# A change to a kernel

A Trainium2 kernel in raw Bass. Each change is traced through the code before it is run; then its result is given, and at the end why.

## The inputs

From the reference program:

~~~python
D_MODEL = 2048
BATCH = 1
SEQ = 256
DEPTH = 1
CHUNK = 64
Q_BLOCK = 128
HEAD_DIM = 128
N_HEADS = 4
BRANCH_W = N_HEADS * HEAD_DIM
N_BRANCH = 3
LEFT_CHUNKS = 8
BAND = (LEFT_CHUNKS + 1) * CHUNK
MAX_REL = 128
N_REL = 2 * MAX_REL + 1
QKVG_COLS = N_BRANCH * 4 * BRANCH_W
IN_COLS = QKVG_COLS + N_HEADS + N_BRANCH * D_MODEL
EPS = 1e-6
NEG = -1e30
CTX_LEN = 256
GRID_W = 64
N_DIR = 2
MIX_WIDTH = D_MODEL
GLA_HEADS = 4
GLA_WIDTH = MIX_WIDTH // 2
GLA_DV = GLA_WIDTH // GLA_HEADS
GLA_DK = GLA_DV // 2
GLA_LR = 16
GLA_NORMALIZER = 16.0
MLSTM_HEADS = 4
MLSTM_WIDTH = MIX_WIDTH - GLA_WIDTH
MLSTM_DV = MLSTM_WIDTH // MLSTM_HEADS
MLSTM_DK = MLSTM_DV // 2
D_FF = 128 * ((8 * D_MODEL // 3 + 127) // 128)
CONV_K = 3
PROJ_SIZES = (GLA_HEADS * GLA_DK, GLA_HEADS * GLA_DK, GLA_WIDTH, GLA_WIDTH, GLA_LR,
              MLSTM_HEADS * MLSTM_DK, MLSTM_HEADS * MLSTM_DK, MLSTM_WIDTH, MLSTM_WIDTH,
              N_DIR * 2 * MLSTM_HEADS)
PROJ_WIDTH = sum(PROJ_SIZES)
def setup_inputs(seed=0):
    out = dict(first_inputs(seed))
    for name, value in second_inputs(seed + 1).items():
        if name != "x":
            out[name + "_2"] = value
    return out
def setup_inputs(seed=0):
    import zlib
    import numpy as np
    out = dict(_drawn_inputs(seed))
    spreads = {}
    factors = {'norm_g': 5.242,
     'b_f': 51.096,
     'b_gate': 8.0,
     'qk_norm_g': 8.0,
     'b_mod_2': 18.256,
     'gla_g_norm_2': 26.152,
     'mlstm_g_norm_2': 200.0,
     'conv_b_2': 64.0,
     'ctx_2': 4.028,
     'c_ctx_2': 3.323,
     'g_norm1_2': 6.475,
     'g_norm2_2': 8.0,
     'gla_w_lr_2': 3.074,
     'gla_b_lr_2': 8.0}
    for name, (base, spread) in spreads.items():
        noise = np.random.default_rng([zlib.crc32(name.encode()), seed]).standard_normal(out[name].shape)
        drawn = base * np.exp(spread * noise) if base else spread * noise
        out[name] = __import__('jax').numpy.asarray(drawn.astype(out[name].dtype))
    for name, factor in factors.items():
        out[name] = (out[name] * factor).astype(out[name].dtype)
    return out
~~~

## The kernel

This version passes the check below. Parts that the changes do not touch are left out, as marked.

~~~python
import concourse.bass as bass
from concourse import mybir
import numpy as np
F32 = mybir.dt.float32
F32R = mybir.dt.float32r
I32 = mybir.dt.int32
ROOT_BITS = 0x5F3759DF
ALU = mybir.AluOpType
ACT = mybir.ActivationFunctionType
AX_X = mybir.AxisListType.X
P = 128
T = 256
RT = T // P
D = 2048
KC = D // P
NBLK = 512
UK = 2
SLOTS = 4
BU = KC // UK
HD = 128
HEADS = 4
BW = HEADS * HD
NBR = 3
# ... lines 24 to 30 left out
GDV = 256
NORMALIZER = 16.0
DC = D // NBLK
U_QKVG = 0
UPU = BW // P // UK
PAIR = BU + UPU
U_GATE0 = U_QKVG + 12 * BU
U_UP0 = U_GATE0 + DC * BU
U_PAIRS = U_UP0 + DC * UPU
# ... lines 40 to 48 left out
B_GATE0, B_UP0, B_PAIRS, B_OUT, B_CTX, B_X, B_OUT2, B_FFN, B_DOWN = 12, 16, 20, 36, 40, 46, 58, 62, 84
def constants():
    t = np.arange(P)
    row, col = t[:, None], t[None, :]
# ... lines 53 to 75 left out
    order, at, parts = {}, 0, []
# ... lines 77 to 82 left out
def level_constants():
    t = np.arange(P)
    row, col = t[:, None], t[None, :]
# ... lines 86 to 105 left out
CTX_COLS = (MK, MV, MV + NBLK, GK, GV, GV + NBLK)
X_COLS = (MQ, MK, MV, MV + NBLK, GQ, GK, GV, GV + NBLK, MO, MO + NBLK, GG, GG + NBLK)
# ... lines 108 to 134 stand in the diff
    def __call__(self, ins):
        self.n += 1
        ins.then_inc(self.sem, 1)
        self.eng.wait_ge(self.sem, self.n + self.off)
    def iteration(self, first, i):
        self.n, self.off = first, i
def build(nc, a):
    base = (nc.sbuf_base + 31) // 32 * 32
    def at(name, shape, dtype, kb):
        return nc.alloc_sbuf_tensor_at(name, shape, dtype, offset=base + int(kb * KB))
# ... lines 145 to 147 left out
    a_hi = at("a_hi", [P, KC, T], F32R, 48)
    a_lo = at("a_lo", [P, KC, T], F32R, 64)
    cst = at("cst", [P, CONST.shape[1]], F32, 80)
    cs = at("cs", [P, KC, 32], F32, 93.5)
    mrow = at("mrow", [P, NBLK], F32, 95.5)
    mraw = at("mraw", [P, SLOTS, UK, NBLK], F32, 97.5)
    x_sb = at("x_sb", [P, RT, D], F32, 113.5)
    xn = at("xn", [P, RT, D], F32, 113.5)
    diag = at("diag", [P, RT, P], F32, 204.5)
    br = [at(f"br{i}", [P, RT, 4 * BW], F32, 129.5 + 16 * i) for i in range(2)]
    ys_hi = at("ys_hi", [P, NBR * HEADS, T], F32R, 161.5)
# ... lines 159 to 164 stand in the diff
    qkgT = at("qkgT", [P, 3, T], F32, 195.5)
    probs = at("probs", [P, RT, T], F32, 198.5)
# ... lines 167 to 175 left out
    vec = at("vec", [P, 160], F32, 207)
    merged = br[0]
# ... lines 178 to 182 left out
    mvr = at("mvr", [P, 2, P], F32, 153.5)
# ... lines 184 to 212 left out
    masked = at("masked", [P, 4, P], F32, 185.5)
    ek = at("ek", [P, 2, 4, P], F32, 197.5)
# ... lines 215 to 221 stand in the diff
    ub = at("ub", [P, 2, RT, NBLK], F32, 183.5)
    gp = at("gp", [P, 2, 6, 66], F32, 191.5)
# ... lines 224 to 227 left out
    cwr = at("cwr", [P, 4, P], F32, 202.5)
    x2_sb = at("x2_sb", [P, RT, D], F32, 48)
# ... lines 230 to 236 stand in the diff
    gemm_ps = nc.alloc_psum_tensor("gemm_ps", [P, 2, RT, NBLK], F32)
    ps = nc.alloc_psum_tensor("ps", [P, 4, NBLK], F32)
    pA, pB, pC, pD = (ps[:, i] for i in range(4))
    ident = C("ident")
    x1_d = nc.dram_tensor("x1_d", [T, D], F32, kind="Internal").ap().rearrange("(r p) d -> p r d", p=P)
    x2_d = nc.dram_tensor("x2_d", [T, D], F32, kind="Internal").ap().rearrange("(r p) d -> p r d", p=P)
    mod_d = nc.dram_tensor("mod_d", [4, 2, MODC], F32, kind="Internal").ap()
# ... lines 244 to 246 left out
    def S(name):
        if name not in sems:
            sems[name] = nc.alloc_semaphore(name)
        return sems[name]
    raw_in = [S(f"raw_in{i}") for i in range(SLOTS)]
# ... lines 252 to 257 stand in the diff
    evac_act, evac_dve = S("evac_act"), S("evac_dve")
    w_in = a["w_in"].rearrange("o (j p) c -> p (o j) c", p=P)
    w_up = a["w_up"].rearrange("o n (j p) c -> p (o n j) c", p=P)
    w_out = a["w_out"].rearrange("o (j p) c -> p (o j) c", p=P)
    w_mod = a["w_mod_2"].rearrange("o (j p) c -> p (o j) c", p=P)
# ... lines 263 to 267 left out
    QKVG_COLS = NBR * 4 * BW
    GATE0 = QKVG_COLS + HEADS
    with nc.Block() as block:
        @block.sync
        def _(sp):
            def unit(q, slot, src):
                if not (isinstance(q, int) and q == 0):
                    sp.wait_ge(lo_done, 4 * q + slot + 1 - SLOTS)
                sp.dma_start(raw[:, slot, 0:src.shape[1], 0:src.shape[2]], src).then_inc(raw_in[slot], 16)
            def mod_unit(m, i):
# ... lines 278 to 283 stand in the diff
                    unit(q + s // SLOTS, s % SLOTS, w[:, row + UK * i:row + UK * i + UK, bass.ds(col, NBLK)])
                    if mod:
                        mod(i)
            def fetches(block):
# ... lines 288 to 293 stand in the diff
                sp.dma_start(vrows[16 * i:16 * i + 16, :], a[name].rearrange("o (j p) -> (o j) p", p=P)).then_inc(S("vec_in"), 16)
            sp.dma_start(vrows[48:52, :], a["qk_norm_g"].rearrange("o g p -> (o g) p")).then_inc(S("vec_in"), 16)
            sp.dma_start(vrows[52:54, :], a["gla_g_norm_2"].rearrange("o (j p) -> (o j) p", p=P)).then_inc(S("vec_in"), 16)
            sp.dma_start(vrows[54:56, :], a["mlstm_g_norm_2"].rearrange("o (j p) -> (o j) p", p=P)).then_inc(S("vec_in"), 16)
            sp.dma_start(vrows[56:72, :], a["c_2"].rearrange("o (j p) -> (o j) p", p=P)).then_inc(S("vec_in"), 16)
            sp.dma_start(vrows[72:88, :], a["c_ctx_2"].rearrange("(j p) -> j p", p=P)).then_inc(S("vec_in"), 16)
            sp.dma_start(rrows[0:HEADS, 0:2 * MAX_REL + 1], a["rel_bias"].rearrange("o h m -> (o h) m")).then_inc(S("vec_in"), 16)
            for rt in range(RT):
                sp.dma_start(x_sb[:, rt], xv[:, rt]).then_inc(S(f"x_in{rt}"), 16)
            units(w_in, 0, 0, count=SLOTS)
            sp.dma_start(cst[:, P:], a["const"][:, P:]).then_inc(S("const_in"), 16)
            for i in range(SLOTS, BU):
                unit(i // SLOTS, i % SLOTS, w_in[:, UK * i:UK * i + UK, 0:NBLK])
            sp.dma_start(fl[:, 0, 0:HEADS], a["b_f"][0].partition_broadcast(P)).then_inc(S("wf_in"), 16)
# ... lines 308 to 314 left out
            sp.wait_ge(S("rel_out"), 16)
            diagonals = bass.AP(tensor=ext_d.tensor, offset=1, ap=[[1, P], [384, HEADS], [1, T]])
            sp.dma_start(relb[:], diagonals).then_inc(S("rel_in"), 16)
            for b in range(2, 12):
                units(w_in, 2 * b, b * NBLK, mod=fetches(b))
            bg = a["b_gate"]
            for g in range(DC):
                if g:
                    sp.wait_ge(used, U_GATE0 + BU * (g - 1) + 1)
                sp.dma_start(brow[:, :], bg[:, g * NBLK:(g + 1) * NBLK]).then_inc(brow_in, 16)
                b = 12 + g
                units(w_in, 2 * b, GATE0 + g * NBLK, mod=fetches(b))
# ... lines 327 to 343 stand in the diff
                units(w_in2, U_CTX // SLOTS + 2 * i, col, mod=fetches(B_CTX + i))
            for i, col in enumerate(X_COLS):
                units(w_in2, U_X // SLOTS + 2 * i, col, mod=fetches(B_X + i))
            for c in range(DC):
                for i in range(BU):
                    row = UK * ((i + BU // 2) % BU)
                    unit(U_OUT2 // SLOTS + 2 * c + i // SLOTS, i % SLOTS, w_out2[:, row:row + UK, c * NBLK:(c + 1) * NBLK])
            def ffn_units(q, f, n):
                for i in range(BU):
                    slot = i % SLOTS
                    sp.wait_ge(lo_done, 4 * q + i + 1 - SLOTS)
# ... lines 355 to 367 left out
            for n in range(4):
                sp.wait_ge(S("out_done"), n + 1)
                rt, cols = n // 2, slice(n % 2 * D // 2, (n % 2 + 1) * D // 2)
                sp.dma_start(out_v[:, rt, cols], x2_sb[:, rt, cols]).then_inc(S("out_in"), 16)
# ... lines 372 to 384 stand in the diff
                for v in range(2):
                    for g in range(4):
                        at_row = 64 * v + 16 * g
                        pool.dma_start(mvr[at_row:at_row + 16, r], mod_d[g, r, v * D:(v + 1) * D].rearrange("(j p) -> j p", p=P)).then_inc(S("mvr_in"), 16)
            pool.dma_start(mvb[:, :], a["b_mod_2"][0, 0:2 * D].rearrange("(j p) -> j p", p=P)).then_inc(S("mvr_in"), 16)
            pool.wait_ge(S("tr_ps"), TR("merged"))
            pool.dma_start(ctx_sb[:], a["ctx_2"].rearrange("o (r p) d -> p (o r) d", p=P)).then_inc(S("ctx_in"), 16)
            pool.dma_start(wsm[:, :, 0:LR], w_in2[:, :, GLR:GLR + LR]).then_inc(S("wsm_in"), 16)
            pool.dma_start(wsm[:, :, LR:2 * LR], w_in2[:, :, MG:MG + LR]).then_inc(S("wsm_in"), 16)
# ... lines 394 to 415 stand in the diff
            for t in range(4):
# ... lines 417 to 419 left out
            pool.wait_ge(evac_dve, 20)
            pool.dma_start(x2_d, xres[:]).then_inc(S("x2_out"), 16)
            pool.wait_ge(S("x2_out"), 16)
            pool.wait_ge(used, U_DOWN)
# ... lines 424 to 431 stand in the diff
            def arrived(q, ffn):
                if isinstance(q, int):
                    return 16 * (q + 1 + min(max(q + 1 - U_FFN // SLOTS, 0), (U_DOWN - U_FFN) // SLOTS))
                return 16 * (q + 1 + q + 1 - U_FFN // SLOTS) if ffn else 16 * (q + 1)
            def split(q, slot, ffn=False):
                act.wait_ge(raw_in[slot], arrived(q, ffn))
                if not (isinstance(q, int) and q == 0):
                    act.wait_ge(used, 4 * q + slot + 1 - SLOTS)
                act.activation(w_hi[:, slot], raw[:, slot], ACT.Copy).then_inc(hi_done, 1)
            def splits(q, lo, hi, ffn=False):
                for i in range(lo, hi):
                    split(q + i // SLOTS, i % SLOTS, ffn)
# ... lines 444 to 447 left out
            def head(r, h, i):
                hh = HEADS * r + h
                src = br[r % 2]
# ... lines 451 to 457 left out
                if i == (6 if r < 2 else 5):
                    if r < 2:
                        act.wait_ge(S("h_mx"), 4 * r + h + 1)
                        for rt in range(RT):
                            n = P * (rt + 1)
                            ins = act.activation(probs[:, rt, 0:n], pC[:, rt * T:rt * T + n], ACT.Exp,
                                                 bias=stat[:, 16 + rt:17 + rt], accum_out=stat[:, 20 + rt:21 + rt])
# ... lines 465 to 733 left out
        def _(dve):
# ... lines 735 to 738 left out
            def splits(q, lo, hi):
                for i in range(lo, hi):
                    split(q + i // SLOTS, i % SLOTS)
# ... lines 742 to 784 left out
            def head(r, h, i):
# ... lines 786 to 821 left out
                        dve.tensor_tensor(zwork[:, 1], zwork[:, 1], C("strict"), ALU.mult).then_inc(S("h_p"), 1)
# ... lines 823 to 825 left out
                if i == 9:
# ... lines 827 to 829 left out
                    dve.tensor_tensor(yT[:, :], pB[:, 0:T], qkgT[:, 2], ALU.mult).then_inc(S("h_y"), 1)
                    dve.wait_ge(S("h_yhi"), hh + 1)
                    dve.tensor_tensor(ys_lo[:, hh], yT[:, :], ys_hi[:, hh].bitcast(F32), ALU.subtract).then_inc(S("h_ylo"), 1)
                    if hh < 2 * HEADS - 1:
                        normed(hh + 1)
            def mod_copy(m):
                dve.wait_ge(mod_used, BU * (m + 1))
# ... lines 837 to 842 stand in the diff
            N = 2 * MAX_REL + 1
            dve.tensor_copy(rel_ext[:, 0:N], rrows[0:HEADS, 0:N])
            dve.tensor_copy(rel_ext[:, N:384], rrows[0:HEADS, N - 1:N].to_broadcast([HEADS, 384 - N])).then_inc(S("rel_ext"), 1)
            dve.wait_ge(S("n_vecT"), 1)
            me(dve.tensor_copy(vec[:, 0:52], pC[:, 0:52]))
            dve.tensor_copy(vec[:, 56:60], pC[:, 52:56])
            dve.memset(cs[:], 0.0).then_inc(S("cs_zero"), 1)
# ... lines 850 to 855 left out
            def forget_gates(B, i):
# ... lines 857 to 859 left out
                if (B, i) == (2, 5):
                    dve.wait_ge(S("f_ps"), 1)
                    dve.tensor_tensor(fl[:, 1:3, 0:HEADS], pC[:, T:T + 64].rearrange("p (r h) -> p r h", r=RT)[:, :, 0:HEADS],
                                      fl[:, 0:1, 0:HEADS].to_broadcast([P, RT, HEADS]), ALU.add).then_inc(S("f_val"), 1)
# ... lines 864 to 870 left out
            for seg in range(4):
                for b in range(4):
                    B = 4 * seg + b
                    for i in range(2, 10):
                        if B == 0:
# ... lines 876 to 883 stand in the diff
                            forget_gates(B, i)
            for c in range(DC):
                splits(U_UP0 // SLOTS, UPU * c + 2, UPU * c + 4)
                dve.wait_ge(used, U_UP0 + UPU * (c + 1))
# ... lines 888 to 911 stand in the diff
                me(dve.scalar_tensor_tensor(out=s, in0=s, scalar=1.0, in1=g, op0=ALU.add, op1=ALU.mult))
            def modulation_vectors():
                dve.wait_ge(S("mv_ps"), 1)
                for r in range(2):
                    mod_vectors(pC[:, r * P:(r + 1) * P], 60 + 32 * r, vec[:, 16:32], pC[:, 2 * P:2 * P + 32])
# ... lines 917 to 922 left out
            for c in range(DC):
                for i in range(2, 10):
                    if c == 0:
# ... lines 926 to 933 stand in the diff
                    if c == 2 and i == 7:
                        modulation_vectors()
                    if c == DC - 1:
                        turned("ctx", i - 2, vec[:, 108:124], vec[:, 92:108])
                        turned_rest("ctx", i - 2)
                dve.wait_ge(used, U_OUT + BU * (c + 1))
# ... lines 940 to 942 left out
                dve.tensor_tensor(xs, gemm_ps[:, c % 2], xs, ALU.add).then_inc(evac_dve, 1)
# ... lines 944 to 949 left out
                dve.wait_ge(S("sm_in"), n + 1)
# ... lines 951 to 958 stand in the diff
                    if cb == 1 and i == 3:
                        small_parts(0)
                    if cb == 1 and i == 5:
                        small_sums(0)
                    if cb == 2 and i == 4:
# ... lines 964 to 1096 left out
            def gated(g):
                cols = slice(g * GDV, (g + 1) * GDV)
# ... lines 1099 to 1118 left out
            def gla_mask(k):
# ... lines 1120 to 1126 left out
                dve.tensor_tensor(masked[:], pC.rearrange("p (l t) -> p l t", l=4), lpair[:, d, 4 * j:4 * j + 4],
                                  ALU.mult).then_inc(S("g_masked"), 1)
# ... lines 1129 to 1131 left out
                ins = dve.tensor_reduce(sc[:, j], masked[:].rearrange("p l t -> p t l"), AX_X, ALU.add)
                if j:
                    me(ins)
                    ins = dve.tensor_tensor(sc[:, 0], sc[:, 0], sc[:, 1], ALU.add)
                ins.then_inc(S("g_mask"), 1)
# ... lines 1137 to 1144 stand in the diff
                    if c == 0:
                        turned("y", i - 2, vec[:, 0:16])
                        turned_rest("y", i - 2)
                    splits(U_OUT2 // SLOTS + 2 * c, i, i + 1)
                    if c == 0:
# ... lines 1150 to 1156 stand in the diff
                    dve.wait_ge(S("xres_in2"), 16)
                dve.wait_ge(used, U_OUT2 + BU * (c + 1))
                cols = slice(c * NBLK, (c + 1) * NBLK)
# ... lines 1160 to 1162 left out
                dve.tensor_tensor(xres[:, :, cols], xres[:, :, cols], sg[:], ALU.add).then_inc(evac_dve, 1)
# ... lines 1164 to 1190 left out
            def ffn_block(b, par, start=2, finish=2):
                for i in range(2, 10):
                    first = isinstance(b, int) and b == 0
# ... lines 1194 to 1202 left out
            first = me.n
# ... lines 1204 to 1216 left out
            for c in range(DC):
# ... lines 1218 to 1222 left out
                cols = slice(c * NBLK, (c + 1) * NBLK)
# ... lines 1224 to 1229 left out
            for rt in range(RT):
                for half in range(2):
                    cols = slice(half * D // 2, (half + 1) * D // 2)
# ... lines 1233 to 1235 left out
        def _(pe):
            def product(u0, slot0, bank, hi, lo, units, chunk0=0, opened=False, after=None, chunks=None, n=NBLK,
                        halfway=None, turning=None, turned=None,
                        turning_next=None):
                if turning:
                    turned = turning[0]
                    turn(*turning, 0)
                    turn(*turning, 1)
                chunks = chunks or units * UK
                for i in range(units):
                    slot = (slot0 + i) % SLOTS
                    if turned:
                        pe.wait_ge(S("tr_lo"), BU * tr_use[turned] + i + 1)
                    pe.wait_ge(lo_done, u0 + i + 1)
                    for kk in range(UK):
                        k = UK * i + kk
                        if k >= chunks:
                            continue
                        for rt in range(RT):
                            tok = slice(rt * P, (rt + 1) * P)
                            for part, (x, w) in enumerate(((hi, w_hi), (hi, w_lo), (lo, w_hi))):
                                mm = pe.matmul(gemm_ps[:, bank, rt, 0:n], x[:, chunk0 + k, tok], w[:, slot, kk, 0:n],
                                               start=(k == 0 and part == 0 and not opened),
                                               stop=(k == chunks - 1 and part == 2))
                        if halfway and kk == 0:
                            halfway(i)
                    mm.then_inc(used, 1)
                    if turning and i + 2 < BU:
                        turn(*turning, i + 2)
                    if turning_next:
                        turn(*turning_next, i)
                    if after:
                        after(i)
            def add_row(bank):
                for rt in range(RT):
                    pe.matmul(gemm_ps[:, bank, rt], C("sel", 1, 0, P), brow[:, :], start=True, stop=False)
            def mod_group(m, half):
                if half == 0 and not (isinstance(m, int) and m == 0):
                    pe.wait_ge(mod_evac, m)
                for slot in range(SLOTS):
                    pe.wait_ge(mod_in[slot], 16 * (2 * m + half + 1))
                for i in range(SLOTS):
                    for kk in range(UK):
                        k = UK * (SLOTS * half + i) + kk
                        g = k % 4
# ... lines 1281 to 1290 stand in the diff
                    pe.wait_ge(S("tr_val"), G - 1)
                if use == "y":
# ... lines 1293 to 1295 left out
                for k in range(UK):
                    for rt in range(RT):
# ... lines 1298 to 1300 left out
                        part = src[:, rt, from_col:from_col + P]
# ... lines 1302 to 1318 left out
            def head(r, h, u):
                hh = HEADS * r + h
                src = br[r % 2]
# ... lines 1322 to 1404 left out
            for seg in range(4):
                for b in range(4):
                    B = 4 * seg + b
# ... lines 1408 to 1412 left out
                    def after(u):
# ... lines 1414 to 1421 left out
            for c in range(DC):
                B = B_UP0 + c
                if c < 2:
                    pe.wait_ge(evac_act, B - 1)
                else:
# ... lines 1427 to 1442 stand in the diff
                def after(u):
                    modulation(B_OUT + c, u)
                    if (c, u) == (2, 3):
# ... lines 1446 to 1448 left out
                        pe.transpose(pC[:, 2 * P:2 * P + 32], mvb[:, :], ident[0:32, 0:32]).then_inc(S("mv_ps"), 1)
                    if (c, u) == (2, 7):
                        pe.wait_ge(S("diag_set"), 2)
                product(U_OUT + BU * c, 0, c % 2, a_hi, a_lo, BU, turning=("merged", merged, False, 0) if c == 0 else None,
                        after=after, turning_next=("ctx", ctx_sb, True, 0) if c == DC - 1 else None)
# ... lines 1454 to 1462 left out
            for cb in range(6):
# ... lines 1464 to 1467 left out
                def after(u):
# ... lines 1469 to 1479 left out
            def step(s):
# ... lines 1481 to 1519 left out
                if 28 <= s < 32:
# ... lines 1521 to 1525 left out
                    bank = (pC, pA)[m % 2]
# ... lines 1527 to 1531 left out
                if 32 <= s < 60:
# ... lines 1533 to 1544 left out
                    if u == 2:
# ... lines 1546 to 1549 left out
                        for d in range(2):
                            r = 4 * d + h
                            mm = pe.matmul(pC[:, d * T:(d + 1) * T], C("sel", 8, r * P, P), mrows[:, d], start=True, stop=True)
                        mm.then_inc(S("m_QK"), 1)
# ... lines 1554 to 1560 stand in the diff
                    pe.wait_ge(S("m_y"), HEADS)
                    for d in range(2):
                        for h in range(HEADS):
                            out = ps[:, 2 * d + h // 2, h % 2 * GDV:(h % 2 + 1) * GDV]
# ... lines 1565 to 1596 left out
            def gla_fill(k):
# ... lines 1598 to 1606 left out
                if j == 0 and c == 0:
# ... lines 1608 to 1610 left out
                    bank = give()
# ... lines 1612 to 1616 left out
                if j == 0:
                    bank = give()
# ... lines 1619 to 1626 left out
                bank = give()
# ... lines 1628 to 1655 left out
            for xb in range(12):
                pe.wait_ge(evac_act, 30 + xb - 1)
                def after(u):
# ... lines 1659 to 1663 left out
            def second_vectors(s):
                if 6 <= s < 10:
                    n = s - 6
                    if n == 0:
                        pe.wait_ge(S("g_masked"), 32)
# ... lines 1669 to 1679 stand in the diff
                    pe.wait_ge(evac_act, 41 + c)
                else:
                    pe.wait_ge(evac_dve, 16 + c - 1)
                def after(u):
# ... lines 1684 to 1703 left out
            def ffn_block(b, par, turned=2, n=NBLK):
# ... lines 1705 to 1708 left out
                product(U_FFN + BU * b, 0, par, a_hi, a_lo, BU, n=n,
                        turning=("x2", xres, True, 0) if isinstance(b, int) and b == 0 else None,
                        after=lambda u: turn_u(b, par, turned) if u == 3 and turned else None)
# ... lines 1712 to 1719 left out
            for c in range(DC):
                if c < 2:
                    pe.wait_ge(evac_act, 63 + c)
                else:
                    pe.wait_ge(evac_dve, 20 + c - 1)
                def after(u):
# ... lines 1726 to 1728 left out
                        pe.wait_ge(S("f_lo"), FB)
                product(U_DOWN + DU * c, (DU * c) % SLOTS, c % 2, ft_hi, ft_lo, DU, chunks=FCH, after=after)
# ... lines 1731 to 1737 stand in the diff
    "w_mod_2", "b_mod_2", "g_norm1_2", "g_norm2_2", "w_in_2", "gla_w_lr_2", "gla_b_lr_2", "mlstm_b_gate_2",
    "gla_g_norm_2", "mlstm_g_norm_2", "w_out_2", "w_up_2", "conv_w_2", "conv_b_2", "w_down_2", "g_final_2",
]
_OUTS = [((1, T, D), "float32")]
# ... lines 1742 to 1761 left out
~~~

## The check

Each version is built for the chip and then run in the instruction-level simulator with its race detector on. The run must end, and the outputs must be finite and agree with the reference within bounds. A version can fail by a data race, a semaphore race, a deadlock, NaN or inf, wrong values, a read of memory that it has not written, or a refusal by the build. The simulator fills memory that was never written with NaN and refuses most reads of bytes that still belong to an earlier tile.

## Change 1, to the kernel above

~~~diff
--- before.py
+++ after.py
@@ -108,27 +108,41 @@
 LR = 16
 MODS = 24
 MODC = 6 * D
-UP_FIRST = 8 * (12 + DC)
+PE_MODS = 8
+SUMS = 8
+SUM_W = 2 * NBLK
+PAIR_SUMS = (2, 3)
 def mod_places():
     after, loads, copies = {}, {}, {}
-    heads = [7 + 16 * n // 3 for n in range(MOD_HEADS)]
-    tail = [8 * (B_OUT + 4) + 8 * n + 4 for n in range(10)]
-    places = heads + [None] * (2 * DC) + [8 * B_OUT + 1 + 16 * n // 3 for n in range(6)] + tail + [8 * (B_X + 4)]
+    places = [7 + 16 * n // 3 for n in range(2 * PE_MODS)]
     for group, place in enumerate(places):
-        if place is None:
-            continue
         after[place // 8, place % 8] = group
         if group % 2:
             copies[(place + 2) // 8, (place + 2) % 8 + 2] = group // 2
-        before = places[group - 1] if group and places[group - 1] is not None else place - 7
         for i in range(4 if group else 0):
-            at = before + 8 + i // 2
-            if place < UP_FIRST:
-                at = min(at, UP_FIRST - 1)
+            at = places[group - 1] + 8 + i // 2
             loads.setdefault((at // 8, at % 8), []).append(4 * group + i)
     return after, loads, copies
-MOD_HEADS = 23
+def sum_places():
+    first = {0: (96, 14), 1: (112, 14), 4: (8 * B_OUT + 8, 16), 5: (8 * B_CTX + 2, 17),
+             6: (8 * B_CTX + 21, 17), 7: (8 * B_X + 0, 18)}
+    ops, loads, folds, copies = {}, {}, {}, {}
+    for n, (start, width) in first.items():
+        at = [start + j * width // 16 for j in range(16)]
+        for j, u in enumerate(at):
+            ops.setdefault(((u - 2) // 8, (u - 2) % 8 + 2), []).append(16 * n + j)
+            if j >= 4:
+                fetched = at[j - 4] + 4
+            elif n - 1 in first:
+                fetched = max(first[n - 1][0] + (12 + j) * first[n - 1][1] // 16 + 4, start - 9 + j)
+            else:
+                fetched = start - 9 + j if n == 0 else 8 * B_OUT + j
+            loads.setdefault((fetched // 8, fetched % 8), []).append(16 * n + j)
+        folds[(at[-1] + 1) // 8, (at[-1] + 1) % 8] = n
+        copies[(at[-1] + 1) // 8, (at[-1] + 1) % 8 + 2] = n
+    return ops, loads, folds, copies
 MOD_AFTER, MOD_LOADS, MOD_COPIES = mod_places()
+SUM_OPS, SUM_LOADS, SUM_FOLDS, SUM_COPIES = sum_places()
 class Count:
     def __init__(self, eng, sem):
         self.eng, self.sem, self.n, self.off = eng, sem, 0, 0
@@ -159,6 +173,7 @@
     ys_lo = at("ys_lo", [P, NBR * HEADS, T], F32R, 173.5)
     brow = at("brow", [1, NBLK], F32, 185.5)
     relb = at("relb", [P, HEADS, T], F32, 189.5)
+    msum = at("msum", [P, 2, NBLK], F32, 189.5)
     tmpT = at("tmpT", [P, 2, UK, T], F32, 193.5)
     sg = at("sg", [P, RT, NBLK], F32, 193.5)
     qkn = at("qkn", [P, RT, 2, HD], F32, 193.5)
@@ -215,7 +230,7 @@
     rk = at("rk", [P, 4, P], F32, 201.5)
     sc = at("sc", [P, 3, P], F32, 203.5)
     gtb = at("gtb", [P, D], F32, 129.5)
-    gtr = at("gtr", [5, D], F32, 137.5)
+    gtr = at("gtr", [2, D], F32, 137.5)
     tmp_dn = at("tmp_dn", [P, RT, NBLK], F32, 191.5)
     ft_hi = at("ft_hi", [P, FCH, T], F32R, 97.5)
     ft_lo = at("ft_lo", [P, FCH, T], F32R, 140.5)
@@ -230,7 +245,7 @@
     squares = at("squares", [P, RT, NBLK], F32, 195.5)
     gt2b = at("gt2b", [P, D], F32, 64)
     gfin = at("gfin", [P, D], F32, 72)
-    gtr2 = at("gtr2", [5, D], F32, 183.5)
+    gtr2 = at("gtr2", [2, D], F32, 183.5)
     def C(name, rows=P, lo=0, n=None):
         s, width = CONST_AT[name]
         return cst[0:rows, s + lo:s + lo + (width if n is None else n)]
@@ -252,6 +267,7 @@
     brow_in = S("brow_in")
     mod_in = [S(f"mod_in{i}") for i in range(SLOTS)]
     mod_used, mod_evac, mod_out = S("mod_used"), S("mod_evac"), S("mod_out")
+    sum_used, sum_fold = S("sum_used"), S("sum_fold")
     tr_use = {"x": 0, "merged": 1, "ctx": 2, "x1": 3, "y": 4, "x2": 5}
     TR = lambda use: BU * (tr_use[use] + 1)
     hi_done, lo_done, used = S("hi_done"), S("lo_done"), S("used")
@@ -278,6 +294,13 @@
                 if not (isinstance(m, int) and 2 * m + i // SLOTS == 0):
                     sp.wait_ge(mod_used, BU * m + i + 1 - SLOTS)
                 sp.dma_start(mraw[:, i % SLOTS], w_mod[:, UK * i:UK * i + UK, bass.ds(m * NBLK, NBLK)]).then_inc(mod_in[i % SLOTS], 16)
+            def sum_unit(n, j):
+                if isinstance(n, int) and 16 * n + j < SLOTS:
+                    sp.wait_ge(mod_used, BU * (PE_MODS - 1) + 4 + j + 1)
+                else:
+                    sp.wait_ge(sum_used, 16 * n + j + 1 - SLOTS)
+                src = w_mod[:, j, bass.ds(PE_MODS * NBLK + n * SUM_W, SUM_W)]
+                sp.dma_start(mraw[:, j % SLOTS].rearrange("p k c -> p (k c)"), src).then_inc(mod_in[j % SLOTS], 16)
             def units(w, q, col, first=0, count=BU, row=0, mod=None):
                 for i in range(count):
                     s = first + i
@@ -288,6 +311,8 @@
                 def of(i):
                     for unit_of in MOD_LOADS.get((block, i), ()):
                         mod_unit(unit_of // BU, unit_of % BU)
+                    for row in SUM_LOADS.get((block, i), ()):
+                        sum_unit(row // 16, row % 16)
                 return of
             sp.dma_start(cst[:, 0:P], a["const"][:, 0:P]).then_inc(S("ident_in"), 16)
             for i, name in enumerate(("norm_g", "g_norm1_2", "g_norm2_2")):
@@ -327,17 +352,21 @@
             for c in range(DC):
                 s = UPU * c
                 units(w_up, U_UP0 // SLOTS + s // SLOTS, c * NBLK, s % SLOTS, UPU)
-            with sp.Fori(0, DC) as c:
-                for j in range(2):
-                    sp.wait_ge(used, U_PAIRS + 2 * PAIR * c + (1 if j else 1 - PAIR))
-                    sp.dma_start(brow[:, :], bg[:, bass.ds((j + 1) * D + c * NBLK, NBLK)]).then_inc(brow_in, 16)
-                    q = U_PAIRS // SLOTS + 2 * PAIR // SLOTS * c
-                    def group_of_pair(i):
-                        if 2 <= i < 4:
-                            for part in range(2):
-                                mod_unit(11 + j + c, 4 * (1 - j) + 2 * (i - 2) + part)
-                    units(w_in, q, GATE0 + (j + 1) * D + c * NBLK, PAIR * j, mod=group_of_pair)
-                    units(w_up, q, c * NBLK, PAIR * j + BU, UPU, row=4 * (j + 1))
+            with sp.Fori(0, DC // 2) as n:
+                for c2 in range(2):
+                    c = 2 * n + c2
+                    for j in range(2):
+                        sp.wait_ge(used, U_PAIRS + 2 * PAIR * c + (1 if j else 1 - PAIR))
+                        sp.dma_start(brow[:, :], bg[:, bass.ds((j + 1) * D + c * NBLK, NBLK)]).then_inc(brow_in, 16)
+                        q = U_PAIRS // SLOTS + 2 * PAIR // SLOTS * c
+                        def row_of_pair(first):
+                            def of(i):
+                                at_unit = 2 * PAIR * c2 + PAIR * j + first + i
+                                if at_unit % 2 == 0 and at_unit < 32:
+                                    sum_unit(PAIR_SUMS[0] + n, at_unit // 2)
+                            return of
+                        units(w_in, q, GATE0 + (j + 1) * D + c * NBLK, PAIR * j, mod=row_of_pair(0))
+                        units(w_up, q, c * NBLK, PAIR * j + BU, UPU, row=4 * (j + 1), mod=row_of_pair(BU))
             for c in range(DC):
                 units(w_out, U_OUT // SLOTS + 2 * c, c * NBLK, mod=fetches(B_OUT + c))
             for i, col in enumerate(CTX_COLS):
@@ -372,13 +401,19 @@
             sp.wait_ge(S("out_in"), 64)
         @block.gpsimd
         def _(pool):
-            def mod_store(lo, hi):
-                with pool.Fori(lo, hi) as m:
-                    pool.wait_ge(mod_evac, m + 1)
-                    for g in range(4):
-                        pool.dma_start(mod_d[g, :, bass.ds(m * NBLK, NBLK)], mrow[32 * g:32 * g + 2, :]).then_inc(mod_out, 16)
-                    pool.wait_ge(mod_out, 64 * (m + 1))
-            mod_store(0, 15)
+            with pool.Fori(0, PE_MODS) as m:
+                pool.wait_ge(mod_evac, m + 1)
+                for g in range(4):
+                    pool.dma_start(mod_d[g, :, bass.ds(m * NBLK, NBLK)], mrow[32 * g:32 * g + 2, :]).then_inc(mod_out, 16)
+                pool.wait_ge(mod_out, 64 * (m + 1))
+            def sum_store(lo, hi):
+                for n in range(lo, hi):
+                    pool.wait_ge(mod_evac, PE_MODS + n + 1)
+                    for half in range(2):
+                        col = PE_MODS * NBLK + n * SUM_W + half * NBLK
+                        pool.dma_start(mod_d[0, 0:1, col:col + NBLK], mrow[32 * half:32 * half + 1, :]).then_inc(mod_out, 16)
+                    pool.wait_ge(mod_out, 64 * PE_MODS + 32 * (n + 1))
+            sum_store(0, 4)
             pool.wait_ge(evac_dve, 12)
             pool.dma_start(xres[:], xv).then_inc(S("xres_in"), 16)
             for r in range(2):
@@ -394,22 +429,19 @@
             pool.dma_start(sx[:, 11, 0:LR], a["mlstm_b_gate_2"].rearrange("o d g h -> o (d g h)")[0].partition_broadcast(P)).then_inc(S("wsm_in"), 16)
             pool.dma_start(wlr[0:LR], a["gla_w_lr_2"].rearrange("o d r k -> r (o d) k")).then_inc(S("wlr_in"), 16)
             pool.dma_start(wlr[LR:LR + 1], a["gla_b_lr_2"]).then_inc(S("wlr_in"), 16)
-            mod_store(15, 17)
+            sum_store(4, 5)
             pool.wait_ge(evac_dve, 16)
             pool.dma_start(x1_d, xres[:]).then_inc(S("x1_out"), 16)
-            mod_store(17, MODS)
+            sum_store(5, SUMS)
             pool.wait_ge(S("g_state"), 2)
             pool.dma_start(lsum[:], a["lsum"].rearrange("p (d l t) -> p d l t", d=2, l=LEVELS)).then_inc(S("lsum_in"), 16)
             pool.dma_start(lpair[:], a["lpair"].rearrange("p (d l t) -> p d l t", d=2, l=LEVELS)).then_inc(S("lsum_in"), 16)
             pool.wait_ge(S("y_ready"), 2 * HEADS)
             pool.wait_ge(S("x1_out"), 16)
-            pool.dma_start(gtr[0:4], mod_d[:, 0, 2 * D:3 * D]).then_inc(S("gtr_in"), 16)
-            pool.dma_start(gtr[4:5], a["b_mod_2"][:, 2 * D:3 * D]).then_inc(S("gtr_in"), 16)
+            pool.dma_start(gtr[0:1], mod_d[0, 0:1, 2 * D:3 * D]).then_inc(S("gtr_in"), 16)
+            pool.dma_start(gtr[1:2], a["b_mod_2"][:, 2 * D:3 * D]).then_inc(S("gtr_in"), 16)
             pool.dma_start(xres[:], x1_d).then_inc(S("xres_in2"), 16)
-            for v in range(2):
-                for g in range(4):
-                    at_row = 64 * v + 16 * g
-                    pool.dma_start(mvr[at_row:at_row + 16, 0], mod_d[g, 0, (3 + v) * D:(4 + v) * D].rearrange("(j p) -> j p", p=P)).then_inc(S("mvr_in2"), 16)
+            pool.dma_start(mvr[0:32, 0], mod_d[0, 0, 3 * D:5 * D].rearrange("(j p) -> j p", p=P)).then_inc(S("mvr_in2"), 16)
             pool.dma_start(mvb[:, :], a["b_mod_2"][0, 3 * D:5 * D].rearrange("(j p) -> j p", p=P)).then_inc(S("mvr_in2"), 16)
             wrows = a["conv_w_2"].rearrange("o y x (f p) -> (o y x f) p", p=P)
             n = 9 * FCH
@@ -424,8 +456,8 @@
             pool.dma_start(x2_sb[:], x2_d).then_inc(S("x2_in"), 16)
             pool.dma_start(gfin[:], a["g_final_2"].partition_broadcast(P)).then_inc(S("x2_in"), 16)
             pool.wait_ge(S("f_fv"), FB)
-            pool.dma_start(gtr2[0:4], mod_d[:, 0, 5 * D:6 * D]).then_inc(S("gtr2_in"), 16)
-            pool.dma_start(gtr2[4:5], a["b_mod_2"][:, 5 * D:6 * D]).then_inc(S("gtr2_in"), 16)
+            pool.dma_start(gtr2[0:1], mod_d[0, 0:1, 5 * D:6 * D]).then_inc(S("gtr2_in"), 16)
+            pool.dma_start(gtr2[1:2], a["b_mod_2"][:, 5 * D:6 * D]).then_inc(S("gtr2_in"), 16)
         @block.scalar
         def _(act):
             me = Count(act, S("act_own"))
@@ -837,6 +869,31 @@
                 if not (isinstance(m, int) and m == 0):
                     dve.wait_ge(mod_out, 64 * m)
                 dve.tensor_copy(mrow[:, :], pD).then_inc(mod_evac, 1)
+            def sum_row(n, j):
+                dve.wait_ge(mod_in[j % SLOTS], 16 * (2 * PE_MODS + 4 * n + j // SLOTS + 1))
+                row = mraw[:, j % SLOTS]
+                if j == 0:
+                    if isinstance(n, int) and n == 0:
+                        dve.wait_ge(mod_used, BU * PE_MODS)
+                        dve.wait_ge(S("h_L"), 2 * HEADS)
+                    else:
+                        dve.wait_ge(sum_fold, n)
+                    dve.tensor_scalar(msum[:], row, cs[:, j, 0:1], None, ALU.mult).then_inc(sum_used, 1)
+                else:
+                    dve.wait_ge(sum_used, 16 * n + j)
+                    dve.scalar_tensor_tensor(out=msum[:], in0=row, scalar=cs[:, j, 0:1], in1=msum[:],
+                                             op0=ALU.mult, op1=ALU.add).then_inc(sum_used, 1)
+            def sum_copy(n):
+                dve.wait_ge(sum_fold, n + 1)
+                dve.wait_ge(mod_out, 64 * PE_MODS + 32 * n)
+                dve.tensor_copy(mrow[0:64, :], pD[0:64, :]).then_inc(mod_evac, 1)
+            def modulation(block, i):
+                if (block, i) in MOD_COPIES:
+                    mod_copy(MOD_COPIES[block, i])
+                if (block, i) in SUM_COPIES:
+                    sum_copy(SUM_COPIES[block, i])
+                for row in SUM_OPS.get((block, i), ()):
+                    sum_row(row // 16, row % 16)
             dve.memset(gbias[:, :], EPS).then_inc(S("eps_set"), 1)
             dve.memset(wf[:], 0.0).then_inc(S("wf_zero"), 1)
             dve.wait_ge(S("vec_in"), 144)
@@ -876,8 +933,7 @@
                             turned("x", i - 2, vec[:, 0:16])
                             turned_rest("x", i - 2)
                         splits(2 * B, i, i + 1)
-                        if (B, i) in MOD_COPIES:
-                            mod_copy(MOD_COPIES[B, i])
+                        modulation(B, i)
                         if seg:
                             head(seg - 1, b, i)
                         else:
@@ -888,24 +944,32 @@
                 cols = slice(c * NBLK, (c + 1) * NBLK)
                 dve.tensor_tensor(merged[:, :, cols], gemm_ps[:, (B_UP0 + c) % 2], xn[:, :, cols], ALU.mult).then_inc(evac_dve, 1)
             first = me.n
-            with dve.Fori(0, DC) as c:
-                me.iteration(first, 2 * c)
-                q = U_PAIRS // SLOTS + 2 * PAIR // SLOTS * c
-                for j in range(2):
-                    splits(q, PAIR * j + 2, PAIR * j + 9)
-                    if j == 0:
-                        mod_copy(11 + c)
-                    splits(q, PAIR * j + 9, PAIR * j + PAIR + 2)
-                    dve.wait_ge(evac_act, 16 + 2 * c + j + 1)
-                    dve.wait_ge(used, U_PAIRS + 2 * PAIR * c + PAIR * (j + 1))
-                    me(dve.tensor_tensor(sg[:], gemm_ps[:, 1], sg[:], ALU.mult))
-                    m = merged[:, :, bass.ds(c * NBLK, NBLK)]
-                    dve.tensor_tensor(m, m, sg[:], ALU.add).then_inc(evac_dve, 1)
+            with dve.Fori(0, DC // 2) as n:
+                me.iteration(first, 4 * n)
+                for c2 in range(2):
+                    c = 2 * n + c2
+                    q = U_PAIRS // SLOTS + 2 * PAIR // SLOTS * c
+                    for j in range(2):
+                        for i in range(2, PAIR + 2):
+                            splits(q, PAIR * j + i, PAIR * j + i + 1)
+                            at_unit = 2 * PAIR * c2 + PAIR * j + i
+                            if at_unit >= 4 and at_unit % 2 == 0 and at_unit < 36:
+                                sum_row(PAIR_SUMS[0] + n, at_unit // 2 - 2)
+                            if at_unit == 38:
+                                sum_copy(PAIR_SUMS[0] + n)
+                        dve.wait_ge(evac_act, 16 + 2 * c + j + 1)
+                        dve.wait_ge(used, U_PAIRS + 2 * PAIR * c + PAIR * (j + 1))
+                        me(dve.tensor_tensor(sg[:], gemm_ps[:, 1], sg[:], ALU.mult))
+                        m = merged[:, :, bass.ds(c * NBLK, NBLK)]
+                        dve.tensor_tensor(m, m, sg[:], ALU.add).then_inc(evac_dve, 1)
             me.iteration(first + 2 * DC, 0)
-            def mod_vectors(bank, cols, g, bias):
+            def mod_vectors(bank, cols, g, bias, parts=4):
                 both = vec[:, cols:cols + 32]
-                dve.tensor_reduce(both.rearrange("p (v j) -> p v j", v=2),
-                                  bank.rearrange("p (v g j) -> p v j g", v=2, g=4), AX_X, ALU.add)
+                if parts == 4:
+                    dve.tensor_reduce(both.rearrange("p (v j) -> p v j", v=2),
+                                      bank.rearrange("p (v g j) -> p v j g", v=2, g=4), AX_X, ALU.add)
+                else:
+                    dve.tensor_copy(both, bank)
                 me(dve.engine_nop())
                 me(dve.tensor_tensor(both, bias, both, ALU.add))
                 s = vec[:, cols + 16:cols + 32]
@@ -926,8 +990,7 @@
                         turned("merged", i - 2)
                         turned_rest("merged", i - 2)
                     splits(U_OUT // SLOTS + 2 * c, i, i + 1)
-                    if (B_OUT + c, i) in MOD_COPIES:
-                        mod_copy(MOD_COPIES[B_OUT + c, i])
+                    modulation(B_OUT + c, i)
                     if c == 2 and i == 3:
                         dve.wait_ge(S("n_ss"), 2)
                         diagonals()
@@ -951,8 +1014,7 @@
             for cb in range(6):
                 for i in range(2, 10):
                     splits(U_CTX // SLOTS + 2 * cb, i, i + 1)
-                    if (B_CTX + cb, i) in MOD_COPIES:
-                        mod_copy(MOD_COPIES[B_CTX + cb, i])
+                    modulation(B_CTX + cb, i)
                     if cb == 5:
                         turned("x1", i - 2, vec[:, 76:92], vec[:, 60:76])
                         turned_rest("x1", i - 2)
@@ -1137,8 +1199,7 @@
             for xb in range(12):
                 for i in range(2, 10):
                     splits(U_X // SLOTS + 2 * xb, i, i + 1)
-                    if (B_X + xb, i) in MOD_COPIES:
-                        mod_copy(MOD_COPIES[B_X + xb, i])
+                    modulation(B_X + xb, i)
                     step(8 * xb + i)
             for c in range(DC):
                 for i in range(2, 10):
@@ -1150,7 +1211,7 @@
                         step(96 + i)
                     if c == 1 and i == 7:
                         dve.wait_ge(S("mv_ps"), 2)
-                        mod_vectors(pC[:, 0:P], 124, vec[:, 32:48], pC[:, P:P + 32])
+                        mod_vectors(pC[:, 0:32], 124, vec[:, 32:48], pC[:, P:P + 32], parts=1)
                         dve.engine_nop().then_inc(S("mv_done"), 1)
                 dve.wait_ge(S("gt_in"), c + 1)
                 if c == 0:
@@ -1281,10 +1342,19 @@
                         mm = pe.matmul(pD[32 * g:32 * g + 32, :], cs[:, k], mraw[:, i, kk],
                                        start=(k < 4), stop=(k >= KC - 4), skip_group_check=True)
                     mm.then_inc(mod_used, 1)
+            def sum_over_partitions(n):
+                pe.wait_ge(sum_used, 16 * (n + 1))
+                pe.wait_ge(mod_evac, PE_MODS + n)
+                for half in range(2):
+                    mm = pe.matmul(pD[32 * half:32 * half + 32, :], C("strict", P, P, 32), msum[:, half], start=True, stop=True,
+                                   skip_group_check=True)
+                mm.then_inc(sum_fold, 1)
             def modulation(block, u):
                 if (block, u) in MOD_AFTER:
                     group = MOD_AFTER[block, u]
                     mod_group(group // 2, group % 2)
+                if (block, u) in SUM_FOLDS:
+                    sum_over_partitions(SUM_FOLDS[block, u])
             def turn(use, src, scaled, first, g):
                 G = BU * tr_use[use] + g
                 if G >= 2:
@@ -1427,16 +1497,18 @@
                     pe.wait_ge(evac_dve, c - 1)
                 product(U_UP0 + UPU * c, UPU * c, B % 2, ys_hi, ys_lo, UPU)
             pe.wait_ge(evac_dve, DC)
-            with pe.Fori(0, DC) as c:
-                for j in range(2):
-                    u0 = U_PAIRS + 2 * PAIR * c + PAIR * j
-                    pe.wait_ge(brow_in, 16 * (DC + 2 * c + j + 1))
-                    pe.wait_ge(evac_act, 16 + 2 * c + j)
-                    add_row(0)
-                    product(u0, PAIR * j, 0, a_hi, a_lo, BU, opened=True,
-                            after=lambda u: mod_group(11 + j + c, 1 - j) if u == 4 else None)
-                    pe.wait_ge(evac_dve, DC + 2 * c + j)
-                    product(u0 + BU, PAIR * j + BU, 1, ys_hi, ys_lo, UPU, chunk0=4 * (j + 1))
+            with pe.Fori(0, DC // 2) as n:
+                for c2 in range(2):
+                    c = 2 * n + c2
+                    for j in range(2):
+                        u0 = U_PAIRS + 2 * PAIR * c + PAIR * j
+                        pe.wait_ge(brow_in, 16 * (DC + 2 * c + j + 1))
+                        pe.wait_ge(evac_act, 16 + 2 * c + j)
+                        add_row(0)
+                        product(u0, PAIR * j, 0, a_hi, a_lo, BU, opened=True,
+                                after=lambda u: sum_over_partitions(PAIR_SUMS[0] + n) if (c2, j, u) == (1, 1, 6) else None)
+                        pe.wait_ge(evac_dve, DC + 2 * c + j)
+                        product(u0 + BU, PAIR * j + BU, 1, ys_hi, ys_lo, UPU, chunk0=4 * (j + 1))
             pe.wait_ge(evac_dve, 12)
             for c in range(DC):
                 pe.wait_ge(evac_dve, 12 + c - 1 if c else 12)
@@ -1554,7 +1626,7 @@
                     if u in (4, 6):
                         d = u == 6
                         if h == 0 and d == 0:
-                            pe.wait_ge(mod_evac, MODS)
+                            pe.wait_ge(mod_evac, PE_MODS + SUMS)
                         pe.wait_ge(S("m_s"), 2 * h + d + 1)
                         num(h, int(d))
                 if s == 60:
@@ -1669,11 +1741,11 @@
                         pe.wait_ge(S("gtr_in"), 32)
                     else:
                         pe.wait_ge(S("gt_in"), n)
-                    pe.matmul(pC, C("neg_all", 5), gtr[:, n * NBLK:(n + 1) * NBLK], start=True, stop=True).then_inc(S("gt_ps"), 1)
+                    pe.matmul(pC, C("neg_all", 2), gtr[:, n * NBLK:(n + 1) * NBLK], start=True, stop=True).then_inc(S("gt_ps"), 1)
                 if s == 12:
                     pe.wait_ge(S("gt_in"), DC)
-                    pe.wait_ge(S("mvr_in2"), 144)
-                    pe.transpose(pC[:, 0:P], mvr[:, 0], ident)
+                    pe.wait_ge(S("mvr_in2"), 32)
+                    pe.transpose(pC[:, 0:32], mvr[0:32, 0], ident[0:32, 0:32])
                     pe.transpose(pC[:, P:P + 32], mvb[:, :], ident[0:32, 0:32]).then_inc(S("mv_ps"), 1)
             for c in range(DC):
                 if c < 2:
@@ -1731,7 +1803,7 @@
                 if c == 0:
                     pe.wait_ge(S("gtr2_in"), 32)
                     for n in range(DC):
-                        mm = pe.matmul(ps[:, n], C("neg_all", 5), gtr2[:, n * NBLK:(n + 1) * NBLK], start=True, stop=True)
+                        mm = pe.matmul(ps[:, n], C("neg_all", 2), gtr2[:, n * NBLK:(n + 1) * NBLK], start=True, stop=True)
                     mm.then_inc(S("gt_ps"), 1)
 _INS = [
     "x", "norm_g", "w_in", "b_f", "b_gate", "qk_norm_g", "rel_bias", "w_up", "w_out", "c_2", "ctx_2", "c_ctx_2",
~~~

### Trace

1. Hunks in order.
   - Tables: `mod_places` keeps 16 half-groups (`PE_MODS = 8`), and the new `sum_places` gives rows, loads, folds and copies for the other 8 x 1024 columns.
   - Buffers: `msum` at 189.5 KB, the offset of `relb`; `gtr` and `gtr2` shrink to 2 rows. New semaphores are `sum_used` and `sum_fold`.
   - Sync engine: `sum_unit` loads `mraw` and bumps `mod_in`; `fetches` calls it; the pair loop becomes `DC // 2` trips of two.
   - GpSimd queue: stores of 8 groups, then `sum_store`; smaller reads of `mod_d`.
   - VectorE: `sum_row`, `sum_copy`, `modulation`, the new pair loop, and `parts=1` in `mod_vectors`.
   - TensorE: `sum_over_partitions` into bank `pD`, the new pair loop, `neg_all` with 2 rows, and a 32-row transpose.

2. `mod_places` by hand. `places = [7 + 16 * n // 3 ...]` gives place 0 = 7, place 1 = 12, place 7 = 44, place 14 = 7 + 74 = 81 and place 15 = 7 + 80 = 87. `after[87 // 8, 87 % 8]` makes `MOD_AFTER[10, 7] = 15`, so TensorE runs `mod_group(7, 1)` after unit 87. The loads of half-group 15 are units 60 to 63 at `places[14] + 8 + i // 2`, that is 89, 89, 90, 90. So `MOD_LOADS[11, 1] = [60, 61]` and `MOD_LOADS[11, 2] = [62, 63]`.

3. Can a load at sync-engine position 89 serve a use after TensorE unit 87? The sync engine runs ahead: `unit` waits `lo_done >= 4 * q + slot + 1 - SLOTS`, which is 86 for unit 89 and 87 for unit 90. These are splits of units up to 86, and their `used` waits need at most 83. TensorE can therefore stand at unit 87 while the sync engine issues 89 and 90. `mod_unit(7, 4..7)` waits `mod_used >= 57..60`, met by half-group 14 after unit 81. Those loads are sound, provided that the sync engine reaches 89 and 90 without needing half-group 15.

4. `sum_places` for n = 0: start 96, width 14. For j below 4, `n - 1 in first` is false because -1 is no key, so `fetched = start - 9 + j`, giving 87, 88, 89, 90. Hence `SUM_LOADS[10, 7]` holds row 0, `[11, 0]` row 1, `[11, 1]` row 2 and `[11, 2]` row 3. Row 0 stands two positions before units 60 and 61.

5. What does row 0 wait for? `sum_unit(0, 0)` meets `16 * n + j < SLOTS`, so it runs `sp.wait_ge(mod_used, BU * (PE_MODS - 1) + 4 + j + 1)` = 56 + 4 + 0 + 1 = 61. As a guard on the reuse of `mraw` slot 0 this is the right number: the last old use of slot 0 is the first step of half-group 15.

6. Who raises `mod_used` to 61? In `mod_group`, `mm.then_inc(mod_used, 1)` stands in the `for i in range(SLOTS)` body, outside the `kk` loop, so each half-group adds 4. Half-groups 0 to 14 give 60. The 61st comes only from half-group 15. Before its first matmul that runs, for every slot, `pe.wait_ge(mod_in[slot], 16 * (2 * m + half + 1))` = 16 * 16 = 256. Each slot gets 16 per half-group load, so 240 after half-groups 0 to 14. The missing 16 come from units 60 to 63.

7. Is the order on the sync engine really 87 before 89? The calls are `for b in range(2, 12): units(w_in, 2 * b, b * NBLK, mod=fetches(b))`, and `units` runs `mod(i)` after each `unit`. Block 10, i = 7 calls `of(7)`, whose second loop runs `sum_unit(0, 0)`. Block 11, i = 1 comes two units later in the same instruction stream. A `wait_ge` on that stream holds everything behind it. Units 60 to 63 are issued by no other engine: the only other caller of `mod_unit` after the change would be the early loads of half-group 0, and the table gives 60 to 63 to block 11.

8. Could another increment satisfy either wait? `mod_in[0]` is also bumped by `sum_unit`, but the first `sum_unit` is the one that is blocked, since its wait precedes its `dma_start`. `mod_used` is raised in the printed code only by `mod_group`. The cycle is closed: the sync engine waits for `mod_used` 61, TensorE waits for `mod_in` 256, and the DMAs that would raise `mod_in` stand behind the sync engine's wait. VectorE then stops too, at the latest at `mod_copy(7)` in block 11, i = 3, which waits `mod_used >= 64`.

9. Does the cycle depend on timing? No: `mod_used` can never pass 60, however early or late each engine arrives. The Trainium skill's page on debugging hangs lists an unsatisfiable set of semaphore waits as a usual cause of a hang.

10. Remaining places, briefly. `msum` takes 2 x 512 x 4 = 4096 bytes, exactly the extent of `relb` (4 x 256 x 4). Row 0 waits `S("h_L") >= 2 * HEADS` before its first write; the increments of `h_L` are in lines left out. That write belongs to block 11, i = 8, after the stop.

11. The fold for n = 0: `at[15]` = 96 + 13 = 109, fold at 110 = (13, 6), copy at (13, 8). VectorE reaches row 15 at (13, 5), ahead of the fold, and at (13, 8) it has split unit 112, so TensorE can reach 110. No second cycle there. `sum_copy` needs 512 + 32 * n on `mod_out`, which matches two DMAs of 16 per sum after 8 groups of 64.

12. In the pair loop rows go at even `at_unit` from 4 to 34, 16 in all, and the fold after (1, 1, 6), unit 2 * 12 / 2 positions past row 15 or later, needs 16 * (n + 1). Sums 2 and 3 follow 0 and 1, and 4 follows in block `B_OUT + 1`. The counts agree.

13. Operands: `scalar_tensor_tensor` takes SBUF inputs and a [P, 1] scalar from `cs`, all starting at partition 0, and TensorE alone writes `pD`. The width of `strict` is in lines left out, so `C("strict", P, P, 32)` is not settled. `gtr` with 2 rows matches `C("neg_all", 2)` in partition count.

14. Weighing: the certain fault is the wait of `sum_unit(0, 0)` for half-group 15 placed before that half-group's own loads. It is met in block 10, before any sum row is computed, on every schedule. The unseen width of `strict` could only matter at build time, with no printed sign of a fault. The forecast is a deadlock.

Verdict before the run: it deadlocks (chance of passing: 3 in 100).

### Result

The version deadlocked.

~~~text
DeadlockException: Deadlock detected!
simulate(): machine quiescent with 9 timeline(s) still parked — deadlock:
  Core 0: ACT waits for SP, SP waits for PE, PE waits for ACT.
  The program has branches, so an instruction said to be still to come may never run.
  Core 0: ACT is stuck at I-2714 (EventSemaphore, just before kernel.py:472): raw_in0 (Sem100) is 352 and must be >= 368. SP I-449 (DMACopy, kernel.py:292) would add 16, but comes 1 instruction after I-447, where SP is stuck; 92 more instructions would add to it.
  Core 0: SP is stuck at I-447 (DMACopy, kernel.py:303): mod_used (Sem109) is 60 and must be >= 61. PE I-10473 (Matmult, kernel.py:1342) would add 1, but comes 18 instructions after I-10452, where PE is stuck; 3 more instructions would add to it.
  Core 0: PE is stuck at I-10452 (EventSemaphore, just before kernel.py:1452): h_PTs (Sem167) is 6 and must be >= 7. ACT I-2788 (Activation, kernel.py:505) would add 1, but comes 51 instructions after I-2714, where ACT is stuck; 5 more instructions would add to it.
  Core 0: PL is stuck at I-17731 (FusedRegOps, just before kernel.py:407): mod_evac (Sem110) is 7 and must be >= 8. DVE I-5626 (TensorCopy, kernel.py:871) would add 1, but comes 30 instructions after I-5574, where DVE is stuck; 7 more instructions would add to it.
  Core 0: DVE is stuck at I-5574 (TensorTensor, kernel
~~~

## Trying a fix

Steps 4 to 8 found this fault: SP is stuck in sum_unit(0, 0), with mod_used 60 and 61 needed. Half-group 15 must supply the rest, but its loads stand at 89 and 90. ACT's raw_in0 needs 368, unit 88. The DVE line is cut. Rows 0 to 3 must follow 90.

~~~diff
--- before.py
+++ after.py
@@ -137,5 +137,5 @@
                 fetched = max(first[n - 1][0] + (12 + j) * first[n - 1][1] // 16 + 4, start - 9 + j)
             else:
-                fetched = start - 9 + j if n == 0 else 8 * B_OUT + j
+                fetched = start - 5 + j if n == 0 else 8 * B_OUT + j
             loads.setdefault((fetched // 8, fetched % 8), []).append(16 * n + j)
         folds[(at[-1] + 1) // 8, (at[-1] + 1) % 8] = n
~~~

Rows 0 to 3 now go out at 91 to 94, after units 60 to 63. By then units up to 91 are issued, so TensorE can finish half-group 15, and VectorE uses rows 0 and 1 only after splitting 96. Later first rows wait for sums whose loads come earlier. Hidden until now: the left-out increments of h_L, the left-out columns of strict, which must be ones, and any left-out user of msum's bytes. The first fault should go; the rest is less certain. Chance of passing: 72 in 100.

The patched version passed the check.

The run confirms that with rows 0 to 3 at 91 to 94 the deadlock is gone, and no second fault showed; the patched version was not run on a chip. The patch cures the fault: each wait keeps its value and all sums stay. It gives up four positions of lead for those four loads. The remarks on `h_L`, on `strict` holding ones and on `msum` guessed at left-out lines.

## Why change 1 failed

The rule comes from the code and the message: on one in-order stream, a load that waits for a buffer's last use must stand after the loads which that use needs.

Before the change `mod_places` placed the loads of `mraw` that stand outside the pair loop, those of half-group 0 excepted. In these blocks most half-groups' stood at `places[group - 1] + 8 + i // 2`, and their waits asked only for uses by the half-group before, so loads stood in the order of their uses. The second table had no tie to the first.

A chip would hang too: the Trainium skill's page on debugging hangs lists unsatisfiable semaphore waits as a cause of a hang.

The trace in hindsight. Steps 4 to 7 decided it, and their numbers hold.

Step 8, "TensorE waits for `mod_in` 256", is not where TensorE stopped: it is parked earlier, on `h_PTs`, and the printed cycle runs through the scalar engine, which the trace missed. The `mod_in` block is real but lies behind.

Step 12, "2 * 12 / 2 positions past row 15", is false: row 15 falls at `at_unit` 34 and the fold at 20 + 10 + 6 = 36, two apart.

Step 1, "for the other 8 x 1024 columns", says too much of `sum_places`: its `first` has only sums 0, 1 and 4 to 7, and the pair loops place sums 2 and 3 by `PAIR_SUMS`.

Doubts about `h_L` and the width of `strict` rested on left-out lines. The patched version settles them for the checker only. Step 14, "could only matter at build time", is false: `C` slices `cst` without checking the constant's width, so a narrow `strict` could hand over a neighbouring constant's columns and give wrong values.

To carry over. When loads that reuse a buffer are added to an in-order issue stream or moved along it, check that the increment each wait needs does not depend, through any engine, on a load standing later in that stream.
